# A change to a kernel

A Trainium2 kernel in Tile for eight cores. Each change is traced through the code before it is run; then its result is given, and at the end why.

## The inputs

From the reference program:

~~~python
D_MODEL = 1024
BATCH = 1
SEQ = 256
DEPTH = 2
N_MIXERS = 2
PLE_DIM = 256
FFN_HIDDEN = ((8 * D_MODEL // 3 + 255) // 256) * 256
DA_HEADS = 8
DA_HEAD_DIM = D_MODEL // (2 * DA_HEADS)
Q_BLOCK = 128
NA_HEADS = 16
NA_HEAD_DIM = D_MODEL // NA_HEADS
GRID_W = 64
NA_KR = 8
NA_KC = 16
NORM_EPS = 1e-6
SUBLN_EPS = 1e-5
DEPTH_2 = 1
N_META = 16
D_MIX = D_MODEL
HEAD_DIM = 64
D_ATTN = D_MIX // 2
N_ATTN_HEADS = D_ATTN // HEAD_DIM
D_CONV = D_MIX - D_ATTN
N_CONV_GROUPS = D_CONV // HEAD_DIM
CONV_WIDTH = 3
D_FF = 4 * D_MODEL
EPS = 1e-5
NEG_INF = -1e30
D_IN_PROJ = 3 * D_ATTN + N_ATTN_HEADS + 3 * D_CONV
_drawn_inputs = setup_float32
def setup_float32(seed=0):
    out = dict(first_inputs(seed))
    for name, value in second_inputs(seed + 1).items():
        if name != "x":
            out[name + "_2"] = value
    return out
def setup_float32(seed=0):
    import zlib
    import numpy as np
    out = dict(_drawn_inputs(seed))
    spreads = {}
    factors = {'norm_ple': 4.416,
     'da_lambda_k1': 8.0,
     'da_lambda_q2': 8.0,
     'out_norm_g_2': 3.834,
     'norm_mlp_g_2': 3.586,
     'final_norm_g_2': 2.697}
    for name, (base, spread) in spreads.items():
        noise = np.random.default_rng([zlib.crc32(name.encode()), seed]).standard_normal(out[name].shape)
        drawn = base * np.exp(spread * noise) if base else spread * noise
        out[name] = __import__('jax').numpy.asarray(drawn.astype(out[name].dtype))
    for name, factor in factors.items():
        out[name] = (out[name] * factor).astype(out[name].dtype)
    return out
def setup_inputs():
    return {k: jnp.asarray(v).astype(jnp.bfloat16) for k, v in setup_float32(0).items()}
~~~

## The kernel

This version passes the check below.

~~~python
import math
import numpy as np
import ml_dtypes
import concourse.bass as bass
import concourse.tile as tile
from concourse import mybir
F32 = mybir.dt.float32
BF = mybir.dt.bfloat16
AF = mybir.ActivationFunctionType
ALU = mybir.AluOpType
AX = mybir.AxisListType
G8 = [list(range(8))]
C8 = ("core_a", "core_b", "hbm")
BIG = 1.0e30
def input_shard_spec():
    return {
        "x": (None, C8, None),
        "p": (None, None, C8, None),
        "na_rpb": (None, C8, None, None),
        "da_w_o": (None, C8, None),
        "ffn_w_gate": (None, None, C8),
        "ffn_w_up": (None, None, C8),
        "ffn_w_down": (None, C8, None),
        "w_ff1_2": (None, None, C8),
        "w_ff2_2": (None, C8, None),
        "b_f_2": (None, C8),
    }
def _consts():
    q = np.arange(256)
    dist = np.abs(q[:, None] - q[None, :]).astype(np.float32) * 8.0
    dist = dist.reshape(2, 128, 256).transpose(1, 0, 2)
    slopes = np.array([-(2.0 ** -(h + 1)) for h in range(8)], np.float32)
    slopes = np.repeat(slopes[:, None], 128, 1)[:, :, None]
    cols = np.arange(64)
    cs = np.clip(cols - 8, 0, 48)
    ok = (cols[None, :] >= cs[:, None]) & (cols[None, :] < cs[:, None] + 16)
    nam = np.where(ok, 0.0, -8.0 * BIG).astype(np.float32)
    nam = np.tile(nam, (2, 4))
    qa = np.arange(256)
    ka = np.arange(272) - 16
    cm = np.where(ka[None, :] <= qa[:, None], 0.0, -8.0 * BIG).astype(np.float32)
    cm = cm.reshape(2, 128, 272).transpose(1, 0, 2)
    ident = np.eye(128, dtype=np.float32)
    blk = np.zeros((128, 128), np.float32)
    blk[:64, :64] = 1
    blk[64:, 64:] = 1
    c = np.concatenate([ident, ident[::-1], blk, np.ones((128, 128), np.float32)], 1)
    return (dist.astype(ml_dtypes.bfloat16), np.ascontiguousarray(slopes), nam.astype(ml_dtypes.bfloat16),
            cm.astype(ml_dtypes.bfloat16), c.astype(ml_dtypes.bfloat16))
E_ = mybir.EngineType
WIN_NS = 2400
EARLY = 16
BEHIND = {24: 1, 39: 2, 60: 3, 76: 4, 95: 5, 99: 6, 117: 7, 132: 8}
def kernel(tc, ins, outs):
    nc = tc.nc
    out = outs[0]
    dist_np, slopes_np, nam_np, cm_np, c_np = _consts()
    dist_d = nc.inline_tensor(dist_np, name="dist_c")
    slopes_d = nc.inline_tensor(slopes_np, name="slopes_c")
    nam_d = nc.inline_tensor(nam_np, name="nam_c")
    cm_d = nc.inline_tensor(cm_np, name="cm_c")
    c_d = nc.inline_tensor(c_np, name="c_c")
    from contextlib import ExitStack
    with ExitStack() as es:
        W = es.enter_context(tc.sbuf_pool(name="wts", bufs=1))
        A = es.enter_context(tc.sbuf_pool(name="act", bufs=1))
        T = es.enter_context(tc.sbuf_pool(name="tmp", bufs=1))
        RX = es.enter_context(tc.sbuf_pool(name="rxp", bufs=3))
        PS = es.enter_context(tc.psum_pool(name="ps", bufs=7))
        PSW = es.enter_context(tc.psum_pool(name="psw", bufs=1))
        es.enter_context(tc.manual_schedule(engines={E_.PE, E_.Activation, E_.DVE, E_.SP}))
        V, S_, P = nc.vector, nc.scalar, nc.tensor
        def ps(shape, dt=F32):
            t = PS.tile([128, 512 if dt == F32 else 1024], dt, name="ps", tag="ps")
            n = int(np.prod(shape[1:]))
            v = t[0:shape[0], 0:n]
            if len(shape) == 3:
                v = v.rearrange("p (a b) -> p a b", a=shape[1])
            return v
        def wt(name, shape):
            if name == "wo0":
                return W.tile(shape, BF, name=name)
            if name[:2] == "wo" or name[:3] == "wpg":
                return W.tile(shape, BF, name=name, tag="wo", bufs=3)
            if name[:3] == "wpp":
                return W.tile(shape, BF, name=name, tag=name, bufs=1)
            if name in ("wqkv0", "wqkv1", "w2"):
                return W.tile(shape, BF, name=name, tag="wq", bufs=2)
            return W.tile(shape, BF, name=name)
        SYNC = mybir.DependencyInfo(mybir.DependencyClass.Sync, mybir.DependencyReason.DATA)
        issued = []
        gates, marks, latest = [], {}, [None]
        def ld(o, i, after=None):
            d = nc.sync.dma_start(out=o, in_=i)
            shape = [int(x) for x in o.shape]
            run = shape[-1] * 2
            t = int(np.prod(shape)) * 2 / 330.0 * min(2.0, max(1.0, 512.0 / run))
            issued.append((d, t))
            if len(issued) - 1 in BEHIND:
                gates.append((d, BEHIND[len(issued) - 1]))
            n, tot = len(issued) - 1, t
            while n > 0 and tot < (WIN_NS if len(issued) > EARLY else 2800) and len(issued) - n < 8:
                n -= 1
                tot += issued[n][1]
            if tot >= WIN_NS:
                tc.add_manual_dep(d.ins, issued[n][0].ins.name, SYNC, reason="load window")
            if after is not None:
                tc.add_manual_dep(d.ins, after.ins.name, SYNC, reason="behind the send")
        LNEXP = "natural_log_exp_and_others"
        gq = nc.gpsimd
        idt = A.tile([128, 128], BF, name="idt")
        gq.memset(idt[:], 0.0)
        gq.affine_select(out=idt[:], in_=idt[:], compare_op=ALU.not_equal, fill=1.0, base=0, pattern=[[-1, 128]], channel_multiplier=1)
        ident = idt[:]
        x_sb = A.tile([32, 1024], BF, name="x_sb")
        ld(x_sb[:], ins["x"][0])
        g1 = A.tile([16, 128], BF, name="g1")
        S_.dma_start(out=g1[:], in_=ins["norm_mix"][:, :].rearrange("l (k p) -> (l k) p", p=128))
        S_.preload_act_table_set(LNEXP)
        dist = A.tile([128, 2, 256], BF, name="dist")
        S_.dma_start(out=dist[:], in_=dist_d[:, :, :])
        pid = nc.sync.partition_id()
        pidg = gq.partition_id()
        wz = A.tile([128, 512], BF, name="wz")
        V.memset(wz[:], 0.0)
        tri = A.tile([128, 272], BF, name="tri")
        gq.memset(tri[:], 8.0)
        gq.affine_select(out=tri[:], in_=tri[:], compare_op=ALU.is_ge, fill=0.0, base=0, pattern=[[1, 272]], channel_multiplier=-1)
        ones_t = A.tile([128, 128], BF, name="ones_t")
        V.memset(ones_t[:], 1.0)
        ones = ones_t[:]
        one32 = A.tile([1, 1], F32, name="one32")
        V.memset(one32[:], 1.0)
        gA = A.tile([5, 128], BF, name="gA")
        V.memset(gA[:], 0.0)
        gB = A.tile([32, 128], BF, name="gB")
        gC = A.tile([39, 128], BF, name="gC")
        V.memset(gC[:], 0.0)
        eps6 = A.tile([128, 1], F32, name="eps6")
        gq.memset(eps6[:], 1e-6)
        eps5 = A.tile([128, 1], F32, name="eps5")
        gq.memset(eps5[:], 1e-5)
        ones32 = A.tile([64, 128], F32, name="ones32")
        gq.memset(ones32[:], 1.0)
        eps56 = A.tile([128, 1], F32, name="eps56")
        gq.memset(eps56[:], 1e-11)
        for i, n in enumerate(["da_lambda_q1", "da_lambda_k1", "da_lambda_q2", "da_lambda_k2"]):
            gq.dma_start(out=gA[1 + i:2 + i, 0:64], in_=ins[n][0:1, :])
        gq.dma_start(out=gA[0:1, :], in_=ins["da_subln"][0:1, :])
        csb = A.tile([128, 256], BF, name="csb")
        rident, blk = csb[:, 0:128], csb[:, 128:256]
        slope = A.tile([128, 1], F32, name="slope")
        bff = A.tile([128, 1], F32, name="bff")
        bfb = A.tile([128, 1], BF, name="bfb")
        bqb = A.tile([128, 128], BF, name="bqb")
        p_sb = A.tile([32, 2, 256], BF, name="p_sb")
        meta_sb = A.tile([16, 1024], BF, name="meta_sb")
        nam = A.tile([128, 256], BF, name="nam")
        cm = A.tile([128, 2, 272], BF, name="cm")
        nabf = A.tile([128, 2, 6, 64], BF, name="nabf")
        wqkv, wo, wg, wu, wd, wpg, wpp = [], [], [], [], [], [], []
        def rows(t, s, n, p0=0, p1=128):
            for i in range(n):
                ld(t[p0:p1, i, 0:512], s[:, i, 0:512])
                ld(t[p0:p1, i, 512:1024], s[:, i, 512:1024])
        def qkv_part(t, src, i, n, after=None):
            sv = src[0, :, bass.ds(pid * 128 + 1024 * i, 128)].rearrange("(k p) c -> p k c", p=128)
            for j in range(8 // n):
                ld(t[:, n * j:n * j + n, 128 * i:128 * i + 128], sv[:, n * j:n * j + n, :], after)
        def load_o(l, src):
            n = 1 if l == 0 else 8
            t = wt(f"wo{l}", [128, n, 1024])
            rows(t, src[0].rearrange("(k p) c -> p k c", p=128), n)
            wo.append(t)
        def load_ffn(l):
            load_gu(l)
            load_wd(l)
            load_wpp(l)
        def load_gu(l):
            for lst, nm, src in ((wg, "wg", ins["ffn_w_gate"]), (wu, "wu", ins["ffn_w_up"])):
                t = wt(f"{nm}{l}", [128, 8, 352])
                sv = src[l].rearrange("(k p) c -> p k c", p=128)
                for j in range(4):
                    ld(t[:, 2 * j:2 * j + 2, :], sv[:, 2 * j:2 * j + 2, :])
                lst.append(t)
        def load_wd(l):
            t = wt(f"wd{l}", [128, 3, 1024])
            for k in range(3):
                n = 128 if k < 2 else 96
                for j in range(2):
                    ld(t[0:n, k, 512 * j:512 * j + 512], ins["ffn_w_down"][l, 128 * k:128 * k + n, 512 * j:512 * j + 512])
            wd.append(t)
        def load_wpp(l):
            t = wt(f"wpp{l}", [128, 2, 1024])
            rows(t, ins["ple_w_proj"][l].rearrange("(k p) c -> p k c", p=128), 2)
            wpp.append(t)
        def load_ple(l):
            t = wt(f"wpg{l}", [128, 8, 1024])
            rows(t, ins["ple_w_gate"][l].rearrange("(k p) c -> p k c", p=128), 8)
            wpg.append(t)
        wps = PSW.tile([128, 512], F32, name="wps")
        def warm(n, dep=None, w=256):
            r = wz[:] if dep is None else dep
            for _ in range(n):
                P.matmul(wps[:, 0:w], wz[:, 0:128], r[:, 0:w], start=True, stop=True)
        GN = {}
        def gains(src, n, nm):
            pt = ps([128, n], BF)
            P.transpose(pt, src, ident[0:n, 0:n])
            t = A.tile([128, n], F32, name=nm)
            V.tensor_copy(t[:], pt)
            return t
        def gbc(n, w, j=None):
            g = GN[n] if j is None else GN[n][:, 4 * j:4 * j + 4]
            return g.unsqueeze(2).to_broadcast([128, 8 if j is None else 4, w])
        def rsqrt(shape, ss, n, eps, tag=""):
            lnv = T.tile(shape, F32, name="lnv", tag=f"lnv{shape[1]}{tag}")
            S_.activation(lnv[:], ss, AF.Ln, bias=eps[:], scale=1.0 / n)
            rs = T.tile(shape, F32, name="rs", tag=f"rs{shape[1]}{tag}", bufs=2 if shape[1] == 32 else 1)
            latest[0] = S_.activation(rs[:], lnv[:], AF.Exp, scale=-0.5)
            return rs
        def flat(t):
            return t[:].rearrange("p k t -> p (k t)")
        def square(h3, tag, dve=False, scale=1.0):
            sq = T.tile([128, 4, 32], BF, name="sq", tag=tag)
            if dve:
                V.tensor_tensor(out=sq[:], in0=h3, in1=h3, op=ALU.mult)
            else:
                S_.activation(sq[:], h3, AF.Square, scale=scale)
            return sq
        def sumsq(sqs):
            ss = ps([128, 32])
            for k in range(8):
                P.matmul(ss, ones, sqs[k // 4][:, k % 4, :], start=(k == 0), stop=(k == 7))
            return ss
        def scaled(h3, g, j, dt=BF, tag="hg"):
            hg = T.tile([128, 4, 32], dt, name="hg", tag=f"{tag}{j}", bufs=2 if tag == "hg" else 1)
            return hg, V.tensor_tensor(out=hg[:], in0=h3, in1=gbc(g, 32, j), op=ALU.mult)
        def preload():
            S_.preload_act_table_set(LNEXP)
        ncoll = [0]
        def xchg(items):
            i = ncoll[0]
            ncoll[0] += 1
            marks[i] = latest[0]
            dsts = []
            for j, (src, shape, dt, tag, kind, pat) in enumerate(items):
                if tag[:3] == "wpp":
                    dsts.append(W.tile(shape, dt, name=f"rx{i}_{j}", tag=tag, bufs=1))
                    continue
                dsts.append(RX.tile(shape, dt, name=f"rx{i}_{j}", tag=tag, bufs={"half": 4, "rs": 2, "small": 2}[tag]))
            with tc.collective(replica_groups=G8, shared_outs=[d[:] for d in dsts], sems=len(items)) as cc:
                incs = []
                for j, (src, shape, dt, tag, kind, pat) in enumerate(items):
                    incs.append(cc.remote_dma_broadcast_einops(dsts[j][:], src, remote_sem=cc.sems[j], **{kind: pat}))
                for j, inc in enumerate(incs):
                    cc.wait_inc(cc.sems[j], inc, acquire=[dsts[j][:]])
            return dsts
        def gather(hg, rs, extra=()):
            its = [(hg[j][:], [128, 4, 8, 32], BF, "half", "repeat", "R p k t -> S p k R t") for j in range(2)]
            its.append((rs[:], [128, 8, 32], F32, "rs", "repeat", "R p t -> S p R t"))
            its += list(extra)
            r = xchg(its)
            ag = [r[j][:].rearrange("p k r t -> p k (r t)") for j in range(2)]
            return [ag, r[2][:].rearrange("p r t -> p (r t)")] + r[3:]
        def mmh(acc, wsl, ag, j):
            for k in range(4):
                P.matmul(acc, wsl(4 * j + k), ag[j][:, k, :], start=(j == 0 and k == 0), stop=(j == 1 and k == 3))
        def cols_half(rhs, w, j):
            acc = ps([128, 4, 32])
            for m in range(4):
                mm = 4 * j + m
                for k in range(8):
                    P.matmul(acc[:, m, :], w[:, k, 128 * mm:128 * mm + 128], rhs[:, k, :], start=(k == 0), stop=(k == 7))
            return acc
        def residual(h, acc, name):
            hnew = A.tile([128, 4, 32], F32, name=name)
            V.tensor_tensor(out=hnew[:], in0=h, in1=acc, op=ALU.add)
            return hnew
        def rscol(rsb):
            acc = ps([128, 2])
            for tt in range(2):
                P.matmul(acc[:, tt:tt + 1], rsb[0:1, 128 * tt:128 * tt + 128], one32[:], start=True, stop=True)
            t = T.tile([128, 2], F32, name="rsc", tag="rsc")
            S_.copy(t[:], acc)
            return t
        def diag(r):
            d = T.tile([128, 128], BF, name="dg", tag="dg", bufs=4)
            V.tensor_scalar(out=d[:], in0=ident, scalar1=r, scalar2=None, op0=ALU.mult)
            return d
        def ttr(S, bias, w, mx, sc):
            ns = T.tile([128, 272], F32, name="ns", tag="ns", bufs=4)
            V.tensor_tensor_reduce(out=ns[:, 0:w], in0=S, in1=bias, op0=ALU.add, op1=ALU.min, scale=-sc, scalar=3.0e38, accum_out=mx)
            return ns
        def expo(ns, w, mx, sm=None):
            p_ = T.tile([128, 272], BF, name="p_", tag="p_", bufs=4)
            S_.activation(p_[:, 0:w], ns[:, 0:w], AF.Exp, bias=mx, scale=-1.0, **({} if sm is None else {"accum_out": sm}))
            return p_
        warm(6, None, 512)
        pt = ps([128, 8, 32], BF)
        for k in range(8):
            P.transpose(pt[:, k, :], x_sb[:, 128 * k:128 * k + 128], ident[0:32, 0:32])
        gt1 = gains(g1[:], 16, "gt1")
        GN["mix0"], GN["mix1"] = gt1[:, 0:8], gt1[:, 8:16]
        hg, sqs = [], []
        for j in range(2):
            t, last = scaled(pt[:, 4 * j:4 * j + 4, :], "mix0", j)
            hg.append(t)
            sqs.append(square(pt[:, 4 * j:4 * j + 4, :], f"sq{j}"))
        t = wt("wqkv0", [128, 8, 384])
        qkv_part(t, ins["da_w_qkv"], 0, 4)
        ld(slope[:], slopes_d[bass.ds(pid, 1), :, :].rearrange("a p b -> (a p) b"))
        qkv_part(t, ins["da_w_qkv"], 1, 4)
        qkv_part(t, ins["da_w_qkv"], 2, 4, last)
        wqkv.append(t)
        load_o(0, ins["da_w_o"])
        load_ffn(0)
        load_ple(0)
        t = wt("wqkv1", [128, 8, 384])
        for i in range(3):
            qkv_part(t, ins["na_w_qkv"], i, 2)
        wqkv.append(t)
        load_o(1, ins["na_w_o"])
        load_ffn(1)
        load_ple(1)
        w2 = wt("w2", [128, 8, 385])
        w_in = ins["w_in_2"][0]
        offs = [0, 1544, 512, 2056, 2568, 1024]
        for i, o in enumerate(offs):
            ld(w2[:, :, 64 * i:64 * i + 64], w_in[:, bass.ds(pid * 64 + o, 64)].rearrange("(k p) c -> p k c", p=128))
        ld(w2[:, :, 384:385], w_in[:, bass.ds(pid + 1536, 1)].rearrange("(k p) c -> p k c", p=128))
        t = wt("wo2", [128, 8, 1024])
        for i in range(2):
            sv = ins["w_out_2"][0, 512 * i:512 * i + 512].rearrange("(k p) c -> p k c", p=64)
            for j in range(8):
                ld(t[64 * i:64 * i + 64, j, :], sv[:, j, :])
        wo.append(t)
        wf1 = wt("wf1", [128, 8, 512])
        sv = ins["w_ff1_2"][0].rearrange("(k p) c -> p k c", p=128)
        for j in range(8):
            ld(wf1[:, j, :], sv[:, j, :])
        wf2 = wt("wf2", [128, 4, 1024])
        rows(wf2, ins["w_ff2_2"][0].rearrange("(k p) c -> p k c", p=128), 4)
        ss = sumsq(sqs)
        warm(5, flat(hg[1]), 128)
        rs = rsqrt([128, 32], ss, 1024, eps6)
        h = []
        for j in range(2):
            t = A.tile([128, 4, 32], F32, name=f"h0_{j}")
            V.tensor_copy(t[:], pt[:, 4 * j:4 * j + 4, :])
            h.append(t)
        ag, rsb = gather(hg, rs)
        def small_0(ld, pid):
            for i, n in [(0, "norm_ffn"), (1, "norm_ple")]:
                ld(gB[16 * i:16 * i + 16, :], ins[n][:, :].rearrange("l (k p) -> (l k) p", p=128))
            ld(p_sb[:], ins["p"][:, 0].rearrange("l t c -> t l c"))
            ld(csb[:], c_d[:, 128:384])
            ld(gC[0:8, :], ins["norm_final"][:].rearrange("(k p) -> k p", p=128))
            for i, n in enumerate(["norm_mix_g_2", "norm_mlp_g_2"]):
                ld(gC[8 + 8 * i:16 + 8 * i, :], ins[n][0].rearrange("(k p) -> k p", p=128))
            ld(gC[24:32, :], ins["final_norm_g_2"][:].rearrange("(k p) -> k p", p=128))
            ld(gC[32:35, :], ins["na_b_qkv"][0].rearrange("(a b) -> a b", a=3)[:, bass.ds(pid * 128, 128)])
            ld(gC[35:36, :].rearrange("p (a b) -> p a b", a=2),
               ins["out_norm_g_2"][0].rearrange("(a b) -> a b", a=2)[:, bass.ds(pid * 64, 64)].unsqueeze(0))
            ld(gC[36:39, 64:128], ins["conv_w_2"][0, :, bass.ds(pid * 64, 64)])
            ld(nam[:], nam_d[:, :])
            base = ins["na_rpb"][0, 0, 0:1, 0:1]
            for h in range(2):
                for r2 in range(2):
                    src = bass.AP(base.tensor, h * 465 + (4 + r2) * 31 - 48, [[1, 64], [31, 6], [1, 64]])
                    ld(nabf[64 * r2:64 * r2 + 64, h, :, :], src)
        small_0(lambda o, i: gq.dma_start(out=o, in_=i), pidg)
        ali = A.tile([128, 2, 256], BF, name="ali")
        V.tensor_scalar(out=ali[:], in0=dist[:], scalar1=slope[:], scalar2=None, op0=ALU.mult)
        pT = A.tile([128, 2, 2, 32], BF, name="pT")
        pp = []
        def ple_pre(l):
            pt = ps([128, 2, 32], BF)
            for k in range(2):
                P.transpose(pt[:, k, :], p_sb[:, l, 128 * k:128 * k + 128], ident[0:32, 0:32])
            V.tensor_copy(pT[:, l], pt)
            acc = ps([128, 8, 32])
            for m in range(8):
                for k in range(2):
                    P.matmul(acc[:, m, :], wpp[l][:, k, 128 * m:128 * m + 128], pT[:, l, k, :], start=(k == 0), stop=(k == 1))
            t = A.tile([128, 8, 32], BF, name=f"pp{l}")
            V.tensor_copy(t[:], acc)
            pp.append(t)
        def qk_psum(l, ag):
            w = wqkv[l]
            accs = [ps([128, 256]), ps([128, 256])]
            for j in range(2):
                for i in range(2):
                    mmh(accs[i], lambda k: w[:, k, 128 * i:128 * i + 128], ag, j)
            return accs
        def scores(q, k_):
            Ss = {}
            for i in range(2):
                for m in range(2):
                    Ss[i, m] = ps([128, 256])
                    P.matmul(Ss[i, m], q[64 * m:64 * m + 64, 128 * i:128 * i + 128], k_[64 * m:64 * m + 64, :], start=True, stop=True)
            return Ss
        def values(l, ag, rc_):
            acc = ps([128, 2, 128])
            for tt in range(2):
                for k in range(8):
                    P.matmul(acc[:, tt, :], ag[k // 4][:, k % 4, 128 * tt:128 * tt + 128], wqkv[l][:, k, 256:384], start=(k == 0), stop=(k == 7))
            v = T.tile([128, 2, 128], BF, name="v", tag="v")
            def fin():
                V.tensor_tensor(out=v[:], in0=acc, in1=rc_[:].unsqueeze(2).to_broadcast([128, 2, 128]), op=ALU.mult)
                return v
            return fin
        def attn0(ag, rsb):
            accs = qk_psum(0, ag)
            qk = []
            for i in range(2):
                sb = T.tile([128, 256], BF, name="qk", tag=f"qk{i}")
                V.tensor_tensor(out=sb[:], in0=accs[i], in1=rsb, op=ALU.mult)
                qk.append(sb)
            gtA = gains(gA[:], 5, "gtA")
            rc_ = rscol(rsb)
            lamp32 = A.tile([64, 2], F32, name="lamp32")
            V.tensor_tensor(out=lamp32[:, 0:1], in0=gtA[0:64, 1:2], in1=gtA[0:64, 2:3], op=ALU.mult)
            V.tensor_tensor(out=lamp32[:, 1:2], in0=gtA[0:64, 3:4], in1=gtA[0:64, 4:5], op=ALU.mult)
            subg = A.tile([128, 1], F32, name="subg")
            lam_init = 0.8 - 0.6 * math.exp(-0.3 * 0)
            V.tensor_scalar(out=subg[:], in0=gtA[:, 0:1], scalar1=1.0 - lam_init, scalar2=None, op0=ALU.mult)
            warm(2, wz)
            Ss = scores(*qk)
            lps = ps([128, 2])
            P.matmul(lps, ones32[:], lamp32[:], start=True, stop=True)
            lame = A.tile([128, 2], F32, name="lame")
            S_.activation(lame[:], lps, AF.Exp)
            nlam = A.tile([128, 1], F32, name="nlam")
            mx = T.tile([128, 4], F32, name="mx", tag="mx")
            sm = T.tile([128, 4], F32, name="sm", tag="sm")
            rc = T.tile([128, 4], F32, name="rc", tag="rc")
            pr = {}
            for i in range(2):
                for m in range(2):
                    c = 2 * i + m
                    ns = ttr(Ss[i, m], ali[:, i, :], 256, mx[:, c:c + 1], 0.125)
                    pr[i, m] = expo(ns, 256, mx[:, c:c + 1], sm[:, c:c + 1])
            V.scalar_tensor_tensor(out=nlam[:], in0=lame[:, 1:2], scalar=-lam_init, in1=lame[:, 0:1], op0=ALU.add, op1=ALU.subtract)
            vfin, vt = values(0, ag, rc_), []
            aT = T.tile([128, 2, 2, 256], BF, name="aT", tag="aT")
            os_ = T.tile([128, 256], BF, name="os", tag="os")
            qs = [slice(0, 128), slice(128, 256)]
            def tr(i):
                V.reciprocal(rc[:, 2 * i:2 * i + 2], sm[:, 2 * i:2 * i + 2])
                d = [diag(rc[:, 2 * i:2 * i + 1])]
                nr1 = T.tile([128, 1], F32, name="nr1", tag="nr1", bufs=2)
                V.tensor_tensor(out=nr1[:], in0=rc[:, 2 * i + 1:2 * i + 2], in1=nlam[:], op=ALU.mult)
                d.append(diag(nr1[:]))
                if i == 0:
                    vt.append(vfin())
                    warm(3)
                for kt in range(2):
                    pt = ps([128, 128])
                    for m in range(2):
                        P.matmul(pt, pr[i, m][:, 128 * kt:128 * kt + 128], d[m][:], start=(m == 0), stop=(m == 1))
                    if kt == 0:
                        V.tensor_copy(aT[:, 0, kt, qs[i]], pt)
                    else:
                        S_.copy(aT[:, 0, kt, qs[i]], pt)
            def pv(i):
                o = ps([128, 128])
                for kt in range(2):
                    P.matmul(o, vt[0][:, kt, :], aT[:, 0, kt, qs[i]], start=(kt == 0), stop=(kt == 1))
                sq = T.tile([128, 128], BF, name="osq", tag="osq", bufs=2)
                S_.activation(sq[:], o, AF.Square)
                return o, sq
            def head_ss(sq):
                ss = ps([128, 128])
                P.matmul(ss, ones, sq[:], start=True, stop=True)
                return ss
            warm(6, qk[1], 256)
            tr(0)
            warm(2)
            o0, sq0 = pv(0)
            warm(3, qk[1])
            ss0 = head_ss(sq0)
            lnv0 = T.tile([128, 128], F32, name="lnv", tag="lnv128_0")
            S_.activation(lnv0[:], ss0, AF.Ln, bias=eps5[:], scale=1.0 / 128)
            tr(1)
            rs0 = T.tile([128, 128], F32, name="rs", tag="rs128_0")
            S_.activation(rs0[:], lnv0[:], AF.Exp, scale=-0.5)
            warm(4, qk[1])
            o1, sq1 = pv(1)
            warm(2)
            ss1 = head_ss(sq1)
            warm(5)
            V.scalar_tensor_tensor(out=os_[:, qs[0]], in0=o0, scalar=subg[:], in1=rs0[:], op0=ALU.mult, op1=ALU.mult)
            rs1 = rsqrt([128, 128], ss1, 128, eps5, "_1")
            latest[0] = V.scalar_tensor_tensor(out=os_[:, qs[1]], in0=o1, scalar=subg[:], in1=rs1[:], op0=ALU.mult, op1=ALU.mult)
            gtB = gains(gB[:], 32, "gtB")
            for i, n in enumerate(["ffn0", "ffn1", "ple0", "ple1"]):
                GN[n] = gtB[:, 8 * i:8 * i + 8]
            return os_
        def attn1(ag, rsb):
            accs = qk_psum(1, ag)
            qk = []
            for i in range(2):
                sb = T.tile([128, 256], BF, name="qk", tag=f"qk{i}")
                V.tensor_tensor(out=sb[:], in0=accs[i], in1=rsb, op=ALU.mult)
                qk.append(sb)
            q, k_ = qk
            rc_ = rscol(rsb)
            warm(1, wz)
            Ss = {}
            for i in range(2):
                for m in range(2):
                    Ss[i, m] = ps([128, 256])
                    ms = slice(64 * m, 64 * m + 64)
                    P.matmul(Ss[i, m], q[ms, 128 * i:128 * i + 128], k_[ms, :], start=True, stop=False)
                    P.matmul(Ss[i, m], bqb[ms, :], k_[ms, :], start=False, stop=True)
            mx = T.tile([128, 4], F32, name="mx", tag="mx")
            pr = {}
            for i in range(2):
                for m in range(2):
                    c = 2 * i + m
                    ns = ttr(Ss[i, m], nab[:, m, i, :], 256, mx[:, c:c + 1], 0.125)
                    pr[i, m] = expo(ns, 256, mx[:, c:c + 1])
            v = values(1, ag, rc_)()
            gq.tensor_tensor(out=v[:], in0=v[:], in1=bvb[:].unsqueeze(1).to_broadcast([128, 2, 128]), op=ALU.add)
            warm(6, k_, 128)
            aT = T.tile([128, 2, 2, 256], BF, name="aT", tag="aT")
            os_ = T.tile([128, 256], BF, name="os", tag="os")
            qs = [slice(0, 128), slice(128, 256)]
            for i in range(2):
                for m in range(2):
                    pt = ps([128, 2, 128])
                    for kt in range(2):
                        P.matmul(pt[:, kt, :], pr[i, m][:, 128 * kt:128 * kt + 128], ident, start=True, stop=True)
                    if m == 0:
                        V.tensor_copy(aT[:, m, :, qs[i]], pt)
                    else:
                        S_.copy(aT[:, m, :, qs[i]], pt)
                    warm(2, k_, 128)
            o, r = {}, {}
            for i in range(2):
                o[i], s = ps([128, 128]), ps([128, 128])
                for m in range(2):
                    ms = slice(64 * m, 64 * m + 64)
                    for kt in range(2):
                        P.matmul(s[ms, :], ones[:, 0:64], aT[:, m, kt, qs[i]], start=(kt == 0), stop=(kt == 1))
                for m in range(2):
                    ms = slice(64 * m, 64 * m + 64)
                    for kt in range(2):
                        P.matmul(o[i][ms, :], v[:, kt, ms], aT[:, m, kt, qs[i]], start=(kt == 0), stop=(kt == 1))
                r[i] = T.tile([128, 128], F32, name="rcp", tag=f"rs128_{i}")
                S_.activation(r[i][:], s, AF.Ln)
            warm(6)
            for i in range(2):
                latest[0] = S_.activation(r[i][:], r[i][:], AF.Exp, scale=-1.0)
                V.tensor_tensor(out=os_[:, qs[i]], in0=o[i], in1=r[i][:], op=ALU.mult)
            return os_
        class Norm:
            def __init__(self, g, dve=False, tag="hg", scale=1.0):
                self.scale_ = scale
                self.g, self.dve, self.hg, self.sq, self.hs, self.tag = g, dve, [], [], [], tag
            def half(self, hj):
                j = len(self.hg)
                self.hs.append(hj)
                self.hg.append(scaled(hj[:], self.g, j, tag=self.tag)[0])
                if not self.dve:
                    self.sq.append(square(hj[:], f"sq{j}", scale=self.scale_))
            def squares(self):
                if self.dve:
                    self.sq = [square(hj[:], f"sq{j}", True) for j, hj in enumerate(self.hs)]
            def scale(self, eps):
                self.squares()
                return rsqrt([128, 32], sumsq(self.sq), 1024, eps)
        def oproj_norm(h, os_, w, g, eps, name, fill=None, rows=False):
            n = Norm(g)
            hs = []
            if rows:
                total = down_rs(w, 1, [128], [os_[:]], lambda dep: (warm(8, dep, 128), warm(4)))
            else:
                (orx,) = xchg([(os_[:].rearrange("p (s t) -> p s t", s=8), [128, 8, 32], BF, "small", "rearrange", "R p S f -> S p R f")])
                warm(9, os_[:])
            for j in range(2):
                if rows:
                    acc = total(j)
                else:
                    acc = cols_half(orx, w, j)
                hs.append(residual(h[j][:], acc, f"{name}{j}"))
                n.half(hs[j])
            warm(5)
            rs = n.scale(eps)
            ag, rsb = gather(n.hg, rs)
            if fill:
                fill(flat(n.hg[1]))
            else:
                warm(10, flat(n.hg[1]), 128)
            return hs, ag, rsb
        def down_rs(wdn, nk, kp, acts, fill):
            ys, accs = [], {}
            def mm(m, k):
                n = kp[k]
                P.matmul(accs[m], wdn[0:n, k, 128 * m:128 * m + 128], acts[k], start=(k == 0), stop=(k == nk - 1))
            def evac(m):
                src = accs[m].rearrange("p (s t) -> p s t", s=8)
                latest[0] = (V.tensor_copy if m % 2 == 0 else S_.copy)(ys[m // 4][:, :, m % 4, :], src)
            for j in range(2):
                ys.append(T.tile([128, 8, 4, 32], BF, name="y", tag=f"y{j}"))
            for m in range(4):
                accs[m] = ps([128, 256])
                for k in range(nk - 1):
                    mm(m, k)
            for m in range(4):
                mm(m, nk - 1)
                evac(m)
            for m in range(4, 8):
                accs[m] = ps([128, 256])
                for k in range(nk):
                    mm(m, k)
                evac(m)
            r = xchg([(ys[j][:].rearrange("p s m t -> p s (m t)"), [128, 8, 128], BF, "half", "rearrange", "R p S f -> S p R f") for j in range(2)])
            yw = ys[1][:, 0].rearrange("p m t -> p (m t)")
            fill(yw)
            def total(j):
                acc = ps([128, 4, 32])
                af = acc.rearrange("p a b -> p (a b)")
                for s in range(8):
                    P.matmul(af, ident, r[j][:, s, :], start=(s == 0), stop=(s == 7))
                return acc
            return total
        def ffn(ag, rsb, l, fill):
            kp = [128, 128, 96]
            g = [ps([kp[m], 256]) for m in range(3)]
            u = []
            def gm(m, j):
                mmh(g[m], lambda k: wg[l][:, k, 128 * m:128 * m + kp[m]], ag, j)
            for m, j in ((0, 0), (1, 0), (0, 1), (1, 1), (2, 0), (2, 1)):
                gm(m, j)
            es, acts = [], []
            def gate(m):
                e = T.tile([128, 256], F32, name="e", tag="e", bufs=3)
                V.tensor_tensor(out=e[0:kp[m]], in0=g[m], in1=rsb[0:kp[m]], op=ALU.mult)
                S_.activation(e[0:kp[m]], e[0:kp[m]], AF.Silu)
                es.append(e)
            def gate2(m):
                V.tensor_tensor(out=es[m][0:kp[m]], in0=es[m][0:kp[m]], in1=rsb[0:kp[m]], op=ALU.mult)
            gate(0)
            gate(1)
            gate2(0)
            gate(2)
            gate2(1)
            act = T.tile([128, 3, 256], BF, name="actv", tag="actv")
            for m in range(3):
                n = kp[m]
                acc = ps([n, 256])
                for j in range(2):
                    mmh(acc, lambda k: wu[l][:, k, 128 * m:128 * m + n], ag, j)
                if m == 1:
                    gate2(2)
                V.tensor_tensor(out=act[0:n, m, :], in0=es[m][0:n], in1=acc, op=ALU.mult)
                acts.append(act[0:n, m, :])
            total = down_rs(wd[l], 3, kp, acts, fill)
            if l == 0:
                preload()
            return total
        def ple(h, total, l, g, mid=None, tail=lambda: warm(8)):
            n = Norm(f"ple{l}")
            hs, z = [], [ps([128, 4, 32]), ps([128, 4, 32])]
            def zpass(j, mh):
                for m in range(4):
                    mm = 4 * mh + m
                    for k in range(4):
                        P.matmul(z[mh][:, m, :], wpg[l][:, 4 * j + k, 128 * mm:128 * mm + 128], n.hg[j][:, k, :],
                                 start=(j == 0 and k == 0 and m == 0), stop=(j == 1 and k == 3 and m == 3))
            def take(j, acc):
                hs.append(residual(h[j][:], acc, f"hf{l}{j}"))
                n.half(hs[j])
            take(0, total(0))
            if mid:
                mid()
                zpass(0, 0)
                take(1, total(1))
            else:
                warm(6)
                take(1, total(1))
                zpass(0, 0)
            zpass(0, 1)
            ss = sumsq(n.sq)
            zpass(1, 0)
            zpass(1, 1)
            warm(8, flat(n.hg[1]), 128)
            warm(7, wz)
            rs = rsqrt([128, 32], ss, 1024, eps6)
            es = [T.tile([128, 4, 32], F32, name="zr", tag=f"zr{j}") for j in range(2)]
            sg = [T.tile([128, 4, 32], BF, name="ple", tag=f"ple{j}") for j in range(2)]
            for j in range(2):
                V.tensor_tensor(out=es[j][:], in0=z[j], in1=rs[:].unsqueeze(1).to_broadcast([128, 4, 32]), op=ALU.mult)
            for j in range(2):
                V.tensor_scalar(out=es[j][:], in0=es[j][:], scalar1=-80.0, scalar2=None, op0=ALU.max)
            for j in range(2):
                S_.activation(es[j][:], es[j][:], AF.Exp, scale=-1.0)
            for j in range(2):
                S_.activation(es[j][:], es[j][:], AF.Ln, bias=1.0)
            for j in range(2):
                S_.activation(sg[j][:], es[j][:], AF.Exp, scale=-1.0)
            warm(1, flat(sg[0]), 128)
            tail()
            nn = Norm(g)
            out_ = [A.tile([128, 4, 32], F32, name=f"hp{l}{j}") for j in range(2)]
            def gated(j):
                V.tensor_tensor(out=sg[j][:], in0=sg[j][:], in1=pp[l][:, 4 * j:4 * j + 4, :], op=ALU.mult)
            def add(j):
                V.tensor_tensor(out=out_[j][:], in0=hs[j][:], in1=sg[j][:], op=ALU.add)
            gated(0)
            gated(1)
            add(0)
            add(1)
            nn.half(out_[0])
            nn.half(out_[1])
            return out_, nn
        def fillp(l):
            def f(dep):
                warm(2, dep, 128)
                ple_pre(l)
                warm(2, dep, 128)
                warm(5)
            return f
        os_ = attn0(ag, rsb)
        nab = A.tile([128, 2, 2, 256], BF, name="nab")
        gts = []
        def fill0(dep):
            for hh in range(2):
                for i in range(2):
                    pt = ps([128, 256])
                    P.matmul(pt, rident, nabf[:, hh, 2 - 2 * i:6 - 2 * i, :].rearrange("p a b -> p (a b)"), start=True, stop=True)
                    V.scalar_tensor_tensor(out=nab[:, hh, i, :], in0=pt, scalar=8.0, in1=nam[:], op0=ALU.mult, op1=ALU.add)
            warm(6, dep, 128)
            warm(2)
        h, ag, rsb = oproj_norm(h, os_, wo[0], "ffn0", eps6, "ha0", fill0, True)
        gq.dma_start(out=bfb[:], in_=ins["b_f_2"][0:1, :].to_broadcast([128, 1]))
        gq.dma_start(out=meta_sb[:], in_=ins["meta_tokens_2"][:, :])
        gq.dma_start(out=cm[:], in_=cm_d[:, :, :])
        total = ffn(ag, rsb, 0, lambda dep: warm(4))
        h, nn = ple(h, total, 0, "mix1", lambda: ple_pre(0))
        rs = nn.scale(eps6)
        ag, rsb = gather(nn.hg, rs)
        gtC = gains(gC[:], 39, "gtC")
        for i, n in enumerate(["final", "mix2", "mlp2", "final2"]):
            GN[n] = gtC[:, 8 * i:8 * i + 8]
        V.tensor_copy(bqb[:], gtC[:, 32:33].to_broadcast([128, 128]))
        bvb = A.tile([128, 128], BF, name="bvb")
        V.tensor_scalar(out=bvb[:], in0=ident, scalar1=gtC[:, 34:35], scalar2=None, op0=ALU.mult)
        pt = ps([128, 128])
        P.matmul(pt, ones, bvb[:], start=True, stop=True)
        V.tensor_copy(bvb[:], pt)
        gfm = A.tile([128, 8], F32, name="gfm")
        V.tensor_tensor(out=gfm[:], in0=GN["final"], in1=GN["mix2"], op=ALU.mult)
        GN["fm"] = gfm[:]
        gg = A.tile([128, 8], F32, name="gg")
        V.tensor_tensor(out=gg[:], in0=GN["final"], in1=GN["final"], op=ALU.mult)
        ggb = A.tile([128, 8], BF, name="ggb")
        V.tensor_scalar(out=ggb[:], in0=gg[:], scalar1=1e-5, scalar2=None, op0=ALU.add)
        cdg = A.tile([128, 3, 64], BF, name="cdg")
        for i in range(3):
            gq.tensor_scalar(out=cdg[64:128, i, :], in0=idt[64:128, 64:128], scalar1=gtC[64:128, 36 + i:37 + i], scalar2=None, op0=ALU.mult)
        warm(14, flat(nn.hg[1]), 128)
        os_ = attn1(ag, rsb)
        h, ag, rsb = oproj_norm(h, os_, wo[1], "ffn1", eps6, "ha1", fillp(1))
        mn = T.tile([128, 8, 16], BF, name="mn", tag="mn")
        def fill1(dep):
            V.tensor_copy(bff[:], bfb[:])
            pt = ps([128, 8, 16], BF)
            for k in range(8):
                P.transpose(pt[:, k, :], meta_sb[:, 128 * k:128 * k + 128], ident[0:16, 0:16])
            mh = T.tile([128, 8, 16], F32, name="mh", tag="mh")
            V.tensor_copy(mh[:], pt)
            sq = T.tile([128, 8, 16], BF, name="msq", tag="msq")
            V.tensor_tensor(out=sq[:], in0=mh[:], in1=mh[:], op=ALU.mult)
            V.tensor_tensor(out=mh[:], in0=mh[:], in1=gbc("mix2", 16), op=ALU.mult)
            ss = ps([128, 16])
            for k in range(8):
                P.matmul(ss, ones, sq[:, k, :], start=(k == 0), stop=(k == 7))
            preload()
            rsm = rsqrt([128, 16], ss, 1024, eps5)
            gq.tensor_tensor(out=mn[:], in0=mh[:], in1=rsm[:].unsqueeze(1).to_broadcast([128, 8, 16]), op=ALU.mult)
        total = ffn(ag, rsb, 1, fill1)
        wa = lambda k: w2[:, k, 0:128]
        wb = lambda k: w2[:, k, 128:256]
        wuu = lambda k: w2[:, k, 256:320]
        lo, hi = slice(0, 64), slice(64, 128)
        qs = [slice(0, 128), slice(128, 256)]
        kc = T.tile([128, 272], BF, name="kc", tag="kc")
        kc2 = T.tile([128, 272], F32, name="kc2", tag="fx")
        z = T.tile([128, 272], BF, name="z", tag="z")
        v2 = T.tile([128, 3, 64], BF, name="v2", tag="v2")
        pre = {}
        def meta_mm():
            accm = ps([128, 2, 16])
            for i, (w, r0) in enumerate([(wb, 0), (wuu, 64)]):
                for k in range(8):
                    P.matmul(accm[r0:128, i, :], w(k), mn[:, k, :], start=(k == 0), stop=(k == 7))
            vm = ps([16, 65])
            for k in range(8):
                P.matmul(vm, mn[:, k, :], w2[:, k, 320:385], start=(k == 0), stop=(k == 7))
            pre["m"] = accm, vm
        h, nn = ple(h, total, 1, "fm", tail=meta_mm)
        warm(6, flat(nn.hg[1]), 128)
        ssx = ps([128, 32])
        for k in range(8):
            P.matmul(ssx, ggb[:, k:k + 1].to_broadcast([128, 128]), nn.sq[k // 4][:, k % 4, :], start=(k == 0), stop=(k == 7))
        ss1 = sumsq(nn.sq)
        lnx = T.tile([128, 32], F32, name="lnx", tag="ln1")
        S_.activation(lnx[:], ssx, AF.Ln, bias=eps56[:], scale=1.0 / 1024)
        rsx = T.tile([128, 32], F32, name="rsx", tag="rsx")
        latest[0] = S_.activation(rsx[:], lnx[:], AF.Exp, scale=-0.5)
        marks["rsx"] = latest[0]
        rs1 = rsqrt([128, 32], ss1, 1024, eps6)
        ag, rsb = gather(nn.hg, rsx)
        hf = []
        for j in range(2):
            t = A.tile([128, 4, 32], F32, name=f"hfin{j}")
            V.tensor_tensor(out=t[:], in0=h[j][:], in1=gbc("final", 32, j), op=ALU.mult)
            hf.append(t)
        h = []
        for j in range(2):
            t = A.tile([128, 4, 32], F32, name=f"h2_{j}")
            V.tensor_tensor(out=t[:], in0=hf[j][:], in1=rs1[:].unsqueeze(1).to_broadcast([128, 4, 32]), op=ALU.mult)
            h.append(t)
        accm, vm = pre["m"]
        lsg = [[T.tile([128, 3], BF, name="lsg", tag=f"lsg{i}{m}") for m in range(2)] for i in range(2)]
        def neg_log_sigmoid(x, n, c0, c1):
            w = c1 - c0
            fa, fn, f32 = (T.tile([128, w], F32, name="lsx", tag=f"lsx{w}{t}") for t in range(3))
            S_.activation(fa[0:n], x, AF.Abs, bias=bff[0:n])
            S_.activation(fa[0:n], fa[0:n], AF.Exp, scale=-1.0)
            V.tensor_scalar(out=fn[0:n], in0=x, scalar1=bff[0:n], scalar2=0.0, op0=ALU.add, op1=ALU.min)
            S_.activation(fa[0:n], fa[0:n], AF.Ln, bias=1.0)
            def rest():
                m = int(c0 == 2)
                V.tensor_tensor(out=lsg[0][m][0:n, c0:c1], in0=fa[0:n], in1=fn[0:n], op=ALU.subtract)
                V.tensor_tensor(out=f32[0:n], in0=fa[0:n], in1=fn[0:n], op=ALU.subtract)
                V.tensor_tensor(out=lsg[1][m][0:n, c0:c1], in0=f32[0:n], in1=lsg[0][m][0:n, c0:c1], op=ALU.subtract)
            return rest
        rest = neg_log_sigmoid(vm[:, 64:65], 16, 2, 3)
        V.tensor_copy(kc[:, 0:16], accm[:, 0, :])
        V.tensor_tensor(out=z[hi, 0:16], in0=kc[hi, 0:16], in1=accm[hi, 1, :], op=ALU.mult)
        rest()
        S_.copy(v2[0:16, 2, :], vm[:, 0:64])
        acc_b, acc_a, vacc = ps([128, 256]), ps([128, 256]), ps([128, 2, 65])
        mmh(acc_b, wb, ag, 0)
        mmh(acc_a, wa, ag, 0)
        for tt in range(2):
            for k in range(8):
                P.matmul(vacc[:, tt, :], ag[k // 4][:, k % 4, 128 * tt:128 * tt + 128], w2[:, k, 320:385], start=(k == 0), stop=(k == 7))
        mmh(acc_b, wb, ag, 1)
        mmh(acc_a, wa, ag, 1)
        racc = ps([128, 2])
        for tt in range(2):
            P.matmul(racc[:, tt:tt + 1], rsb[0:1, 128 * tt:128 * tt + 128], one32[:], start=True, stop=True)
        kws = [144, 272]
        S = {i: ps([128, kws[i]]) for i in (1, 0)}
        for i in (1, 0):
            for p_ in range(2):
                P.matmul(S[i], lsg[p_][1][0:16, 2:3].to_broadcast([16, 128]), tri[0:16, 0:kws[i]], start=(p_ == 0), stop=False)
        acc_u = ps([128, 256])
        rc_ = T.tile([128, 2], F32, name="rsc", tag="rsc")
        V.tensor_copy(rc_[:], racc)
        fx = T.tile([128, 2], F32, name="fx", tag="lsx")
        V.tensor_tensor(out=fx[:], in0=vacc[:, :, 64], in1=rc_[:], op=ALU.mult)
        rest = neg_log_sigmoid(fx[:], 128, 0, 2)
        V.tensor_tensor(out=kc[:, 16:272], in0=acc_b, in1=rsb, op=ALU.mult)
        gq.tensor_tensor(out=kc2[hi, 16:272], in0=kc[hi, 16:272], in1=rsb[hi], op=ALU.mult)
        qb = T.tile([128, 256], BF, name="qb", tag="qk0")
        V.tensor_tensor(out=qb[:], in0=acc_a, in1=rsb, op=ALU.mult)
        rest()
        for tt in range(2):
            S_.activation(v2[:, tt, :], vacc[:, tt, 0:64], AF.Copy, scale=rc_[:, tt:tt + 1])
        mmh(acc_u[hi], wuu, ag, 0)
        for i in (1, 0):
            P.matmul(S[i], qb[0:64, qs[i]], kc[0:64, 0:kws[i]], start=False, stop=False)
        for i in (1, 0):
            for p_ in range(2):
                for kt in range(i + 1):
                    P.matmul(S[i][:, 16 + 128 * kt:kws[i]], lsg[p_][0][:, kt:kt + 1].to_broadcast([128, 128]), tri[:, 0:kws[i] - 16 - 128 * kt],
                             start=False, stop=(p_ == 1 and kt == i))
        mmh(acc_u[hi], wuu, ag, 1)
        prs = {}
        mx = T.tile([128, 4], F32, name="mx", tag="mx")
        sm = T.tile([128, 4], F32, name="sm", tag="sm")
        for i in (1, 0):
            ns = ttr(S[i], cm[:, i, 0:kws[i]], kws[i], mx[:, i:i + 1], 0.125)
            prs[i] = expo(ns, kws[i], mx[:, i:i + 1], sm[:, i:i + 1])
        V.tensor_tensor(out=z[hi, 16:272], in0=kc2[hi, 16:272], in1=acc_u[hi, :], op=ALU.mult)
        y2 = T.tile([128, 256], F32, name="y2", tag="y2")
        os_ = T.tile([128, 256], BF, name="os", tag="os")
        warm(3)
        aT = T.tile([128, 2, 2, 256], BF, name="aT", tag="aT")
        aTm = [T.tile([16, 128], BF, name="aTm", tag=f"aTm{i}") for i in range(2)]
        pt1, pt1m, pt0 = ps([128, 2, 128]), ps([16, 128]), ps([128, 2, 128])
        for kt in range(2):
            P.matmul(pt1[:, kt, :], prs[1][:, 16 + 128 * kt:144 + 128 * kt], ident, start=True, stop=True)
        P.matmul(pt1m, prs[1][:, 0:16], ident, start=True, stop=True)
        P.matmul(pt0[:, 0, :], prs[0][:, 16:144], ident, start=True, stop=True)
        P.matmul(pt0[0:16, 1, :], prs[0][:, 0:16], ident, start=True, stop=True)
        V.tensor_copy(aT[:, 0, 0:2, qs[1]], pt1)
        S_.copy(aTm[1][:], pt1m)
        S_.copy(aT[:, 1, 0, 0:128], pt0[:, 0, :])
        S_.copy(aTm[0][:], pt0[0:16, 1, :])
        es2 = T.tile([128, 2], BF, name="es2", tag="es2")
        V.scalar_tensor_tensor(out=es2[:], in0=sm[:, 0:2], scalar=64.0 * 1e-5, in1=sm[:, 0:2], op0=ALU.mult, op1=ALU.mult)
        cvp = ps([128, 256])
        for j in range(3):
            P.matmul(cvp[hi], cdg[hi, j, :], z[hi, 14 + j:270 + j], start=(j == 0), stop=(j == 2))
        V.tensor_tensor(out=y2[hi, :], in0=cvp[hi, :], in1=qb[hi, :], op=ALU.mult)
        sqc = T.tile([128, 256], BF, name="sqc", tag="sqc")
        V.tensor_tensor(out=sqc[hi, :], in0=y2[hi, :], in1=y2[hi, :], op=ALU.mult)
        yg = T.tile([128, 256], F32, name="yg", tag="yg")
        gq.tensor_scalar(out=yg[hi, :], in0=y2[hi, :], scalar1=gtC[hi, 35:36], scalar2=None, op0=ALU.mult)
        epsv = A.tile([128, 1], F32, name="epsv")
        gq.memset(epsv[lo, :], 0.0)
        gq.memset(epsv[hi, :], 1e-5)
        os = {}
        for i in (1, 0):
            os[i] = ps([64, 128])
            for kt in range(i + 1):
                P.matmul(os[i], v2[:, kt, :], aT[:, 0, kt, qs[1]] if i else aT[:, 1, 0, 0:128], start=(kt == 0), stop=False)
            P.matmul(os[i], v2[0:16, 2, :], aTm[i][:], start=False, stop=True)
            S_.activation(sqc[lo, qs[i]], os[i], AF.Square)
        rs = {}
        for i in (1, 0):
            ss = ps([128, 128])
            P.matmul(ss[lo], blk[:, 0:64], sqc[:, qs[i]], start=True, stop=False)
            P.matmul(ss[hi], blk[:, 64:128], sqc[:, qs[i]], start=True, stop=True)
            P.matmul(ss[lo], es2[:, i:i + 1].to_broadcast([128, 64]), ident, start=False, stop=True)
            rs[i] = T.tile([128, 128], F32, name="rsh", tag=f"rs128_{i}")
            S_.activation(rs[i][:], ss, AF.Ln, bias=epsv[:], scale=1.0 / 64)
        warm(9)
        for i in (1, 0):
            latest[0] = S_.activation(rs[i][:], rs[i][:], AF.Exp, scale=-0.5)
            V.scalar_tensor_tensor(out=os_[lo, qs[i]], in0=os[i], scalar=gtC[lo, 35:36], in1=rs[i][lo, :], op0=ALU.mult, op1=ALU.mult)
        gq.tensor_tensor(out=os_[hi, qs[1]], in0=yg[hi, qs[1]], in1=rs[1][hi, :], op=ALU.mult)
        V.tensor_tensor(out=os_[hi, qs[0]], in0=yg[hi, qs[0]], in1=rs[0][hi, :], op=ALU.mult)
        h, ag, rsb = oproj_norm(h, os_, wo[2], "mlp2", eps5, "h2a")
        act = T.tile([128, 4, 256], BF, name="act2", tag="act2")
        accs = [ps([128, 256]) for _ in range(4)]
        for j in range(2):
            for m in range(2):
                mmh(accs[m], lambda k: wf1[:, k, 128 * m:128 * m + 128], ag, j)
        for m in range(2, 4):
            for j in range(2):
                mmh(accs[m], lambda k: wf1[:, k, 128 * m:128 * m + 128], ag, j)
        for m in range(4):
            rl = T.tile([128, 256], F32, name="rl", tag="e", bufs=3)
            V.scalar_tensor_tensor(out=rl[:], in0=accs[m], scalar=0.0, in1=rsb, op0=ALU.max, op1=ALU.mult)
            S_.activation(act[:, m, :], rl[:], AF.Square)
        total = down_rs(wf2, 4, [128] * 4, [act[:, m, :] for m in range(4)], lambda dep: warm(6, dep, 128))
        hgf, sqs = [], []
        for j in range(2):
            t = residual(h[j][:], total(j), f"h2f{j}")
            hgf.append(scaled(t[:], "final2", j)[0])
            sqs.append(square(t[:], f"sq{j}"))
        po = ps([128, 2, 128], BF)
        for m in range(8):
            j, b = m // 2, m % 2
            P.transpose(po[32 * j:32 * j + 32, b, :], hgf[m // 4][:, m % 4, :], ident, tile_position=(0, 32 * j))
        ssc = ps([128, 2])
        for k in range(8):
            for j in range(4):
                P.matmul(ssc[32 * j:32 * j + 32, 0:1], sqs[k // 4][:, k % 4, :], ones[:, 0:1], start=(k == 0), stop=(k == 7),
                         tile_position=(0, 32 * j))
        rsf = rsqrt([128, 1], ssc[:, 0:1], 1024, eps5)
        ot = T.tile([128, 256], BF, name="ot", tag="ot")
        V.tensor_scalar(out=ot[:], in0=po.rearrange("p a b -> p (a b)"), scalar1=rsf[:], scalar2=None, op0=ALU.mult)
        orx = xchg([(ot[64 * a:64 * a + 64, :], [64, 8, 256], BF, f"wpp{a}", "repeat", "R p f -> S p R f") for a in range(2)])
        for j in range(4):
            eng = nc.sync if j % 2 == 0 else nc.scalar
            eng.dma_start(out=out[0, :, 256 * j:256 * j + 256].rearrange("(r t) c -> t r c", t=32),
                          in_=orx[j // 2][32 * (j % 2):32 * (j % 2) + 32, :, :])
        for d, nm in gates:
            tc.add_manual_dep(d.ins, marks[nm].ins.name, SYNC, reason="behind the send")
~~~

## The check

Each version is built for the chip and then run in the instruction-level simulator with its race detector on. The run must end, and the outputs must be finite and agree with the reference within bounds. A version can fail by a data race, a semaphore race, a deadlock, NaN or inf, wrong values, a read of memory that it has not written, or a refusal by the build. The simulator fills memory that was never written with NaN and refuses most reads of bytes that still belong to an earlier tile. Tile gives a tile its slot at its first write; tiles of one tag take their slots in the order in which the code first writes them, while other ready work may be reordered; a deadlock over slots is found when the kernel is built.

## Change 1, to the kernel above

~~~diff
--- before.py
+++ after.py
@@ -50,7 +50,7 @@
 E_ = mybir.EngineType
 WIN_NS = 2400
 EARLY = 16
-BEHIND = {24: 1, 39: 2, 60: 3, 76: 4, 95: 5, 99: 6, 117: 7, 132: 8}
+BEHIND = {25: 1, 28: 2, 47: 3, 63: 4, 79: 5, 82: 6, 102: 7, 111: 8, 134: 9, 137: 10}
 def kernel(tc, ins, outs):
     nc = tc.nc
     out = outs[0]
@@ -801,12 +801,14 @@
             for k in range(8):
                 P.matmul(vm, mn[:, k, :], w2[:, k, 320:385], start=(k == 0), stop=(k == 7))
             pre["m"] = accm, vm
+            warm(4)
         h, nn = ple(h, total, 1, "fm", tail=meta_mm)
         warm(6, flat(nn.hg[1]), 128)
         ssx = ps([128, 32])
         for k in range(8):
             P.matmul(ssx, ggb[:, k:k + 1].to_broadcast([128, 128]), nn.sq[k // 4][:, k % 4, :], start=(k == 0), stop=(k == 7))
         ss1 = sumsq(nn.sq)
+        warm(5)
         lnx = T.tile([128, 32], F32, name="lnx", tag="ln1")
         S_.activation(lnx[:], ssx, AF.Ln, bias=eps56[:], scale=1.0 / 1024)
         rsx = T.tile([128, 32], F32, name="rsx", tag="rsx")
~~~

### Trace

1. The hunks, in order.
 - Hunk 1 replaces `BEHIND`, load index → collective number. It touches only the manual Sync edges added in the last loop, from `marks[nm]` to load `d`. No tile, shape or semaphore is named.
 - Hunk 2 adds `warm(4)` at the end of `meta_mm`: four matmuls of 256 columns into `wps` (pool `psw`, its own bank).
 - Hunk 3 adds `warm(5)` after `ss1 = sumsq(nn.sq)`: the same bank.

2. Number the loads, since `BEHIND` tests `len(issued) - 1`, so `x_sb` is 0.
 - wqkv0 part 0 is 1–2, slope 3, part 1 is 4–5, part 2 is 6–7.
 - wo0 is 8–9 (n=1, two halves). wg0 is 10–13, wu0 14–17, wd0 18–23, wpp0 24–27, wpg0 28–43.
 - wqkv1 is 44–55 (three parts, four loads each), wo1 56–71.
 - wg1 is 72–75, wu1 76–79, wd1 80–85, wpp1 86–89, wpg1 90–105.
 - w2: six column blocks 106–111, the last column 112.
 - wo2 is 113–128, wf1 129–136, wf2 137–144.
 The old key 24 falls on the first wpp0 load and the new keys 28 and 137 on the first loads of wpg0 and wf2, which agrees with the count.

3. Number the collectives by `ncoll`. 0 is the first gather. 1 is the reduce in `oproj_norm` of layer 0, 2 its gather. 3 is ffn0's reduce, 4 the gather after `ple` 0. 5 and 6 are layer 1's exchange and gather, 7 is ffn1's reduce, 8 is `gather(nn.hg, rsx)`. 9 and 10 are the `wo[2]` exchange and gather, 11 is wf2's reduce, 12 the output. `marks[i] = latest[0]` is taken on entry to `xchg`.

4. Does any gate hold back a load that its own mark needs? SP is in `manual_schedule`, so a gated load also stops every later one.
 - 25 behind 1: mark 1 is the last `os_` write of `attn0`, needing wqkv0 and slope, at most 7. Closed.
 - 28 behind 2: this needs wo0, 8–9. Closed.
 - 47 behind 3: mark 3 is ffn0's last evacuation, needing at most 23. Closed.
 - 63 behind 4: needs wpp0 and wpg0, at most 43. Closed.
 - 79 behind 5: `attn1` needs wqkv1, at most 55. Closed.
 - 82 behind 6: needs wo1, at most 71. `fillp(1)` reads wpp1 (86–89), but it is called after `ag, rsb = gather(n.hg, rs)`, so mark 6 is already behind it. Closed.
 - 102 behind 7: mark 7 needs wg1, wu1 and wd1, at most 85. wpg1 is read in `zpass`, after `total(0)`, hence after collective 7. Closed.

5. 111 behind 8. Load 111 is `i=5` of the `offs` loop, writing `w2[:, :, 320:384]`; 112 writes column 384 and queues behind it on SP. Who reads these first? `meta_mm`: `P.matmul(vm, mn[:, k, :], w2[:, k, 320:385], ...)`. It is called as `tail()` inside `ple(h, total, 1, "fm", tail=meta_mm)`, before collective 8 is traced.

6. What is mark 8? After `ple` returns, `latest[0]` is set to the rsx Exp, then `rs1 = rsqrt([128, 32], ss1, 1024, eps6)` sets it to rs1's Exp. `gather(nn.hg, rsx)` then stores that Exp as `marks[8]`. It reads `lnv`, made by Ln from `ss1`, made by `sumsq(nn.sq)` on TensorE.

7. Could TensorE run `sumsq(nn.sq)` before the `vm` matmuls? The kernel puts `E_.PE` in `manual_schedule`, so the traced order is kept: `accm`, `vm`, `warm(4)`, then `warm(6, ...)`, ssx, ss1. The Trainium skill's TensorE page says only LDWEIGHTS are pulled ahead, while MATMULs stay in program order. So ss1 comes strictly after the `vm` matmuls.

8. The cycle: load 111 waits for rs1's Exp; that waits for ss1; ss1 sits behind the `vm` matmuls on TensorE; those wait for loads 111 and 112. Did the earlier table avoid it? It had `117: 7, 132: 8`, so every w2 load (≤112) was free after mark 6, and 132 lies in wf1, first read after collective 10. The cycle comes from the new key and has no data-dependent escape.

9. The rest. 134 behind 9: mark 9 needs w2, at most 112. 137 behind 10: mark 10 needs wo2, at most 128, and `wf2` is read later. Both would close.

10. The added warms. `warm(4)` and `warm(5)` use `wz`, written by `V.memset(wz[:], 0.0)`, 128 stationary columns and 256 moving, with `start=True, stop=True` into `wps`. Does `start` disturb an open group? `wps` has its own pool with one bank, and the zero region is that bank only, while `accm`, `vm` and ssx lie in `ps`. No other engine touches `wps`. Closed.

11. One fault, certain on every schedule that keeps the traced TensorE order: gate `111: 8` closes a wait cycle through SP, TensorE and ScalarE. Nothing in the other gates or the warms is met earlier as a race or bad value. The forecast is a deadlock, found at build or as a stalled simulation.

Verdict before the run: it deadlocks (chance of passing: 3 in 100).

### Result

The version deadlocked.

~~~text
concourse.bass_interp.DeadlockException: Deadlock detected!
Core 0, ins I-320, InstDMACopy from kernel.py::94 deadlocked waiting for instruction I-1757, InstActivation from kernel.py::220 to complete in instruction I-320
Core 0, ins I-321, InstDMACopy from kernel.py::94 deadlocked waiting for instruction I-320, InstDMACopy from kernel.py::94 to start in instruction I-321
Core 0, ins I-323, InstDMACopy from kernel.py::94 deadlocked waiting for instruction I-321, InstDMACopy from kernel.py::94 to start in instruction I-323
Core 0, ins I-328, InstDMACopy from kernel.py::94 deadlocked waiting for instruction I-327, InstDMACopy from kernels/tile_own_26b801
~~~

## Trying a fix

Steps 5 to 8 found this. I-320, a load from `kernel.py::94`, is likely load 111; I-1757, the activation at line 220, is likely `marks[8]`. I-321 queues behind; the last line is cut. Gate 8 needs a load first read after collective 8: 113, the first of wo2.

~~~diff
--- before.py
+++ after.py
@@ -51,5 +51,5 @@
 WIN_NS = 2400
 EARLY = 16
-BEHIND = {25: 1, 28: 2, 47: 3, 63: 4, 79: 5, 82: 6, 102: 7, 111: 8, 134: 9, 137: 10}
+BEHIND = {25: 1, 28: 2, 47: 3, 63: 4, 79: 5, 82: 6, 102: 7, 113: 8, 134: 9, 137: 10}
 def kernel(tc, ins, outs):
     nc = tc.nc
~~~

Loads up to 112 then wait for no mark past 7, so all of w2 arrives before `meta_mm` needs it. Load 113 starts wo2, read only after collective 9. Its slot under tag `wo` comes from wpg0, last read in `ple` 0, long before mark 8. Gates 134 and 137 still hold back only wf1 and wf2. A second fault hidden by the deadlock remains possible but looks unlikely. Chance of passing: 93 in 100.

The patched version passed the check.

The run confirms that moving gate 8 from load 111 to 113 ends the deadlock and that no hidden fault fails the check; it was not made on a chip. The patch cures the fault for the check and adds no order. It gives up only holding loads 111 and 112 behind collective 8. Any wo2 load, 113 to 128, could carry the gate as well. The warms passed, but no run tested them alone.

## Why change 1 failed

The deciding rule comes from the code: a gated load must not be, or precede in SP order, a load that its mark depends on, and TensorE's kept order counts among those dependences. The first kernel kept to it with `99: 6`, `117: 7` and `132: 8`: no w2 load stood behind a mark later than 6, and key 132 lies in wf1.

On a chip. The build stops while the instructions are being ordered, so no program exists and nothing reaches a chip.

The trace in hindsight. The forecast was right, by the real cause. Steps 5 to 8 decided it: the load numbers, the collective numbers and the key 111 all recount as stated.

Step 4 is false about two marks. It calls mark 1 the last `os_` write of `attn0`, with loads up to 7. In layer 0 `oproj_norm` runs with `rows=True`, so `down_rs` evacuates its sums and sets `latest[0]` before it calls `xchg`; mark 1 is the last of those evacuations, a `S_.copy`, and it needs wo0, loads 8 and 9. Key 25 still lies above 9. For mark 7 step 4 says "needs wg1, wu1 and wd1, at most 85". `fillp(1)` runs `ple_pre(1)` on TensorE before ffn1, and that reads wpp1, loads 86 to 89, so the bound is 89. Key 102 still lies above it.

Step 7 took the kept TensorE order from `E_.PE` in `manual_schedule`; the deadlock agrees with it. The message also bears out step 4's claim that a gated load stops later ones, since I-321 waits for I-320 to start. Steps 9 and 10 found gates 134 and 137 and the warms harmless, and the patched version, which keeps them all, passed.

To carry over. When load gates are renumbered, number the loads and the marks, then list every load that the mark's producer needs, including loads read by earlier instructions in the kept order of any engine on the way, such as the matmuls before it on TensorE. Each of those must be numbered below the gated load on the same SP queue.
